# A change to a kernel

A Trainium2 kernel in raw Bass. Each change is traced through the code before it is run; then its result is given, and at the end why.

## The inputs

From the reference program:

~~~python
D_MODEL = 1024
BATCH = 1
SEQ = 512
DEPTH = 2
GRID_W = 64
CTX_LEN = 256
HEAD_DIM = 64
ROPE_BASE = 10000.0
EPS = 1e-6
NEG_INF = -1e30
ATTN_SCALE = HEAD_DIM ** -0.5
Q_BLOCK = 128
CHUNK = 128
A_GROUPS = 4
A_GROUP_DIM = 128
A_WIDTH = A_GROUPS * A_GROUP_DIM
B_HEADS = 4
B_QK_WIDTH = 2 * B_HEADS * HEAD_DIM
B_V_DIM = 2 * HEAD_DIM
B_V_WIDTH = B_HEADS * B_V_DIM
KV_START = 2 * A_WIDTH + B_QK_WIDTH
EVEN_IN = 2 * A_WIDTH + 2 * B_QK_WIDTH + B_V_WIDTH
EVEN_OUT = A_WIDTH + B_V_WIDTH
C_HEADS = 16
C_KV_HEADS = 4
C_GROUP = C_HEADS // C_KV_HEADS
WINDOW = 128
C_Q_WIDTH = C_HEADS * HEAD_DIM
C_KV_WIDTH = C_KV_HEADS * HEAD_DIM
C_IN = C_Q_WIDTH + 2 * C_KV_WIDTH
FFN_HIDDEN = ((8 * D_MODEL + 3 * 256 - 1) // (3 * 256)) * 256
N_EVEN = (DEPTH + 1) // 2
N_ODD = DEPTH // 2
ALPHA = (2 * DEPTH) ** 0.25
BETA = (8 * DEPTH) ** -0.25
LN_EPS = 1e-6
D_FF = ((math.ceil(8 * D_MODEL / 3) + 255) // 256) * 256
RWKV_HEAD = 64
D_A = 3 * D_MODEL // 4
H_A = D_A // RWKV_HEAD
def setup_inputs(seed=0):
    out = dict(first_inputs(seed))
    for name, value in second_inputs(seed + 1).items():
        if name != "x":
            out[name + "_2"] = value
    return out
def setup_inputs(seed=0):
    import zlib
    import numpy as np
    out = dict(_drawn_inputs(seed))
    spreads = {}
    factors = {'norm1_g': 8.0,
     'norm2_g': 6.718,
     'sgu_b': 3.604,
     'diff_lq1': 200.0,
     'diff_lk1': 4.423,
     'diff_lq2': 4.447,
     'diff_subln_g': 8.0,
     'odd_sink': 8.0,
     'final_g': 2.812,
     'ctx_2': 14.806,
     'ada_b_2': 5.44,
     'ev_w2_2': 8.0,
     'ev_a0_2': 8.0,
     'ev_a2_2': 6.339,
     'ev_k_k_2': 170.932,
     'ev_k_a_2': 6.936,
     'ev_r_k_2': 3.054,
     'ev_lnx_g_2': 200.0,
     'ev_lnx_b_2': 200.0,
     'ev_pool_scale_2': 37.187,
     'od_rpb_2': 64.0}
    for name, (base, spread) in spreads.items():
        noise = np.random.default_rng([zlib.crc32(name.encode()), seed]).standard_normal(out[name].shape)
        drawn = base * np.exp(spread * noise) if base else spread * noise
        out[name] = __import__('jax').numpy.asarray(drawn.astype(out[name].dtype))
    for name, factor in factors.items():
        out[name] = (out[name] * factor).astype(out[name].dtype)
    return out
~~~

## The kernel

This version passes the check below. Parts that the changes do not touch are left out, as marked.

~~~python
import math
from contextlib import ExitStack
import concourse.bass as bass
from concourse import mybir
F32 = mybir.dt.float32
F32R = mybir.dt.float32r
ALU = mybir.AluOpType
ACT = mybir.ActivationFunctionType
AX = mybir.AxisListType
P = 128
D = 1024
KC = D // P
LAT, CTX = 512, 256
TOK = LAT + CTX
HEAD = 64
# ... lines 16 to 20 left out
RING = 4
RING_SLOTS = 5
RING_FLOATS = 5632
EPS = 1e-6
GN_EPS = 64e-5
ALPHA = 4 ** 0.25
LAM_INIT = 0.8 - 0.6 * math.exp(-0.3 * 0)
SCALE = HEAD ** -0.5
RC = 64
NCH = TOK // RC
# ... lines 31 to 44 left out
PAIRCOL = {n: c for c, n in enumerate(["mu0r", "mu0k", "mu0v", "mu1r", "mu1k", "mu1v", "w0_0", "w0_1", "a0_0", "a0_1",
                                       "k_k", "k_a", "r_k", "lnx_g", "lnx_b"])}
NPAIR = len(PAIRCOL)
ROWCOL = {"lam": 0, "sink": 256, "sgu_b": 272}
NROWS = 784
class Stage:
    def __init__(self, k, name):
        self.k, self.name = k, name
# ... lines 53 to 59 left out
        self.block = self.stack.enter_context(k.nc.Block(f"{self.name}_{k.stage_no}", no_gpsimd_drain=True))
        k.stage_no += 1
        return self
    def sem(self, name):
        s = self.k.nc.alloc_semaphore(f"{self.name}_{self.k.stage_no}_{name}", num=self.ids.pop(0))
        self.mine.append(s)
        return s
    def sb(self, name, shape, dtype=F32):
        return self.k.tmp.enter_context(self.k.nc.sbuf_tensor(f"{self.name}_{self.k.stage_no}_{name}", shape, dtype))
    def clear_last(self, pool):
        if self.clear:
            pool.drain()
            pool.sem_clear(range(self.clear[0], self.clear[-1] + 1))
# ... lines 73 to 76 left out
class Feed:
    def __init__(self, k, plan, ring, name):
        self.plan, self.at = plan, 0
        self.ring = ring
        self.landed = [k.nc.alloc_semaphore(f"{name}_landed{s}") for s in range(RING_SLOTS)]
        self.used = [k.nc.alloc_semaphore(f"{name}_used{s}") for s in range(RING_SLOTS)]
        base = [0] * RING_SLOTS
        self.base = []
        for _, n, pattern in plan:
# ... lines 86 to 89 left out
        _, _, pattern = self.plan[stage]
        slot = pattern[j][0]
        before = self.base[stage][slot] + sum(1 for e in pattern[:j] if e[0] == slot)
        return slot, before, sum(1 for e in pattern if e[0] == slot)
    def issue(self, sp, stage, i, ahead=None, only=None):
        for j, (slot, src, mul, off) in enumerate(self.plan[stage][2]):
# ... lines 96 to 102 left out
            if mul is None:
                sp.dma_start(self.ring[:, slot, :], src).then_inc(self.landed[slot], 16)
# ... lines 105 to 107 left out
            sp.dma_start(self.ring[:, slot, 0:w], t).then_inc(self.landed[slot], 16)
    def program(self, sp, side=None):
        s = self.at
        n = self.plan[s][1]
        self.issue(sp, s, 0, ahead=False)
# ... lines 113 to 123 left out
    def wait(self, pe, i, j):
        slot, before, per = self.count(self.at, j)
        pe.wait_ge(self.landed[slot], 16 * per * i + 16 * (before + 1))
        return slot
    def done(self, matmul, j):
        matmul.then_inc(self.used[self.count(self.at, j)[0]], 1)
    def wait_done(self, eng, i, j):
# ... lines 131 to 143 stand in the diff
        feed = self.k.feed
        slot, before, per = feed.count(feed.at, j)
# ... lines 146 to 164 stand in the diff
        pairs = ((0, 0), (0, 1), (1, 0))
        for n, (a, b) in enumerate(pairs):
            mm = pe.matmul(dst, weights[a], values[b], start=first and n == 0, stop=last and n == 2)
        return mm
class VectorProducts:
    def __init__(self, k, st, names):
        self.k, self.names = k, names
        self.vec = st.sb("mod_vec", [P, KC, 32])
        self.zeroed, self.vec_ready = st.sem("mod_zeroed"), st.sem("mod_vec_ready")
    def scalar(self, act):
        act.wait_ge(self.zeroed, 1)
        for s, name in enumerate(self.names):
            ins = act.activation(self.vec[:, :, s], col(self.k, name, 0, KC), ACT.Silu)
        ins.then_inc(self.vec_ready, 1)
    def clear(self, dve):
        dve.memset(self.vec[:, :, :], 0.0).then_inc(self.zeroed, 1)
    def product(self, pe, acc, c, weights):
        q = c % 4
        return pe.matmul(acc[32 * q:32 * q + 32, :], self.vec[:, c, :], weights, start=c < 4, stop=c >= 4)
class ModulationProducts(VectorProducts):
    def __init__(self, k, st, names):
        super().__init__(k, st, names)
        self.pick4, self.pick = st.sb("mod_pick4", [P, 4, 2]), st.sb("mod_pick", [P, 2])
        self.pick_landed, self.pick_ready = st.sem("mod_pick_landed"), st.sem("mod_pick_ready")
    def load(self, sp):
        picked = self.k.io["ident"].rearrange("p (q r) -> p q r", q=4)[:, :, 0:2]
        sp.dma_start(self.pick4[:, :, :], picked).then_inc(self.pick_landed, 16)
    def vector(self, dve):
        self.clear(dve)
        self.add_picks(dve)
# ... lines 195 to 200 left out
    def turn(self, pe, bank, at, rows, n):
        return pe.matmul(bank[:, bass.ds(at, 2)], rows[:, n * P:(n + 1) * P], self.pick[:, :], start=True, stop=True)
class SideModulation:
    def __init__(self, k, st, names, groups=6 * D // 512, bank=6, at=0):
        self.k, self.groups = k, groups
        self.products = ModulationProducts(k, st, names)
        self.rows = st.sb("side_rows", [P, 512])
        self.rows_copied, self.turned = st.sem("side_rows_copied"), st.sem("side_turned")
        self.bank, self.acc = k.ps[:, bank, at:at + 8 * groups], k.ps[:, 7, :]
# ... lines 210 to 225 left out
    def turn(self, pe, group):
        pe.wait_ge(self.rows_copied, group + 1)
        if isinstance(group, int) and group == 0:
            pe.wait_ge(self.products.pick_ready, 1)
        for n in range(4):
            mm = self.products.turn(pe, self.bank, 8 * group + 2 * n, self.rows, n)
        mm.then_inc(self.turned, 1)
    def finish(self, dve, dst, bias):
        dve.wait_ge(self.turned, self.groups)
        both = self.bank.rearrange("p (n s) -> p n s", s=2)
        for s in range(2):
            dve.tensor_tensor(dst[:, :, s], both[:, :, s], bias, ALU.add)
def spans(tokens):
    return [(0, LAT, 0), (LAT, TOK, 1)] if tokens == TOK else [(0, LAT, 0)]
class K:
    pass
def program(nc, io, out):
    k = K()
    k.nc = nc
    k.io = io
    k.stage_no = 0
    with ExitStack() as ctx:
        def sb(name, shape):
            return ctx.enter_context(nc.sbuf_tensor(name, shape, F32))
        k.h = sb("h", [P, KC, TOK])
        k.ring_flat = sb("ring", [P, RING_FLOATS])
        k.ring = k.ring_flat[:, 0:RING_SLOTS * KC * P].rearrange("p (s w) -> p s w", s=RING_SLOTS)
        k.small = sb("small", [P, NSMALL])
        k.mod, k.mod_next = sb("mod_even", [P, 6 * KC, 2]), sb("mod_odd", [P, 6 * KC, 2])
        k.ones = sb("ones", [P, P])
# ... lines 256 to 262 stand in the diff
        k.column_mask = sb("column_mask", [P, 3, 32])
        k.pair_landed = nc.alloc_semaphore("pair_landed")
        k.bias_landed = [nc.alloc_semaphore(f"bias_landed{j}") for j in range(4)]
        k.feed = Feed(k, weight_plan(io), k.ring, "weights")
        k.side = Feed(k, side_plan(io), None, "side")
        first = max(s.num for s in k.side.used) + 1
        k.sem_pools = [range(first, first + 58), range(first + 58, first + 116)]
        k.padded = nc.dram_tensor("padded_bias", (16 * DR, PADW), F32).ap()
# ... lines 271 to 278 stand in the diff
            project_in(k, "diff_in", DIFF_WORK, 5, TOK, rope=True)
        with ExitStack() as k.tmp:
# ... lines 281 to 293 left out
        with mixer(k, True, TOK, lora=True):
# ... lines 295 to 300 left out
        project_out(k, TOK, 2, False, restore=True)
# ... lines 302 to 315 left out
class mixer:
    def __init__(self, k, split, mo_tokens, qkv=None, lora=False):
        self.k, self.split, self.mo_tokens, self.qkv, self.lora = k, split, mo_tokens, qkv, lora
    def __enter__(self):
# ... lines 320 to 328 left out
        if self.lora:
            wide = lambda name: k.mo_stack.enter_context(k.nc.sbuf_tensor(f"{name}{k.stage_no}", [P, 2, TOK], F32R))
            k.lora = (wide("lora_high"), wide("lora_low"), k.mo_stack.enter_context(k.nc.sbuf_tensor(f"lora_gate{k.stage_no}", [P, TOK], F32)))
# ... lines 332 to 334 left out
def open_mo(k, tokens):
    k.mo = k.mo_stack.enter_context(k.nc.sbuf_tensor(f"mo{k.stage_no}", [P, KC, tokens], F32))
class channel_mixer(mixer):
    def __init__(self, k, tokens):
        self.k, self.tokens = k, tokens
# ... lines 340 to 348 left out
        k.hn, k.cross = (highs[0], lows[0]), (highs[1], lows[1])
def stream_buffers(k, stack, split):
    new = lambda name, dt: stack.enter_context(k.nc.sbuf_tensor(f"{name}{k.stage_no}", [P, KC, TOK], dt))
    k.split = split
    k.hn = (new("hn_high", F32R), new("hn_low", F32R)) if split else new("hn", F32)
# ... lines 354 to 357 left out
WINDOW_WORK = [("key", [8], 0), ("key", [9], 1)] + [("q", [i], i) for i in range(8)] + [("v", [10, 11], 0)]
NEIGHBOUR_FEATURES = [(kind, [base + i], i) for i in range(8) for kind, base in (("q", 0), ("key", 8))]
NEIGHBOUR_WORK = (NEIGHBOUR_FEATURES[0:5] + [("v", [16, 17, 18, 19], 0)] + NEIGHBOUR_FEATURES[5:11] +
                  [("v", [20, 21, 22, 23], 4)] + NEIGHBOUR_FEATURES[11:16])
# ... lines 362 to 369 stand in the diff
        pairs = d[:, :, 0:(HALF - 1) * P].rearrange("(h q n) p (c w) -> h c q p n w", h=2, q=2, w=2 * P)
        singles = d.rearrange("(h n) p (c w) -> h c p n w", h=2, w=P)
# ... lines 372 to 376 left out
        source = {"g": lambda n: g[pair_chunk(n)], "u": lambda n: u[pair_chunk(n)],
                  "d": down}
# ... lines 379 to 386 stand in the diff
        out(io["odd_out"]), ffn(io["ffn_g1"], io["ffn_u1"], io["ffn_d1"]),
        ("lora", 1, [(n % 4, rw, 0, 18 + j) for n, j in enumerate(LORA_ORDER)]),
        ("rwkv_in", 1, [((1 + n) % RING, rw, 0, tile) for n, tile in enumerate(RWKV_TILES)]),
        out(io["ev_out"]), ffn(io["ffn_g2"], io["ffn_u2"], io["ffn_d2"]),
        ("neighbour", 1, [(j % RING, nw, 0, tile) for j, tile in enumerate(entry_tiles(NEIGHBOUR_WORK))]),
        out(io["od_out"]), ffn(io["ffn_g3"], io["ffn_u3"], io["ffn_d3"]),
    ]
def side_plan(io):
    late = ("late", 8, [(s, io["ada0"], 4, 16 + s) for s in range(SIDE)])
    return [late] + [("side", 1, [(s % 2, io[w], 0, s) for s in range(48)]) for w in ("ada1", "ada2", "ada3")]
def col(k, name, at=0, n=1):
    a = COL[name][0] + at
# ... lines 399 to 490 stand in the diff
    sp.wait_ge(k.bias_sem, 16)
# ... lines 492 to 503 left out
        mm = pe.matmul(k.ps[32 * i:32 * i + 32, bank, 0:q], k.ones[:, 0:32], values[:, q * i:q * (i + 1)], start=first, stop=last)
    return mm
class StreamSums:
    def __init__(self, k, st, tokens, bank, updated, base, squares=None, per=1):
        self.per = per
        self.k, self.tokens, self.bank, self.updated, self.base, self.sq = k, tokens, bank, updated, base, squares
        self.squared, self.summed = st.sem("stream_squared"), st.sem("stream_summed")
    def scalar(self, act, c):
        act.wait_ge(self.updated, self.base + self.per * (c + 1))
        if c >= len(self.sq):
            act.wait_ge(self.summed, c - len(self.sq) + 1)
        act.activation(self.sq[c % len(self.sq)], self.k.h[:, c, 0:self.tokens], ACT.Square).then_inc(self.squared, 1)
# ... lines 516 to 524 left out
    def __init__(self, k, st, tokens):
        self.k, self.n, self.q = k, tokens, tokens // 4
        self.pick, self.picks_ready = st.sb("pick", [P, 4, P], F32R), st.sem("picks_ready")
        self.factor = st.sb("factor", [P, self.q])
        self.high, self.low = st.sb("factor_high", [P, self.q], F32R), st.sb("factor_low", [P, self.q], F32R)
# ... lines 530 to 556 left out
class NormedStream:
    crosses = False
    def __init__(self, k, st, tokens, scale_at, shift_at, gain, offset=None, kept=False, context=False, by_columns=False,
                 squares=None, root_stays=False, rooted=False, bank=6, r=2, vectors=None):
        self.rooted = rooted
        self.k, self.tokens, self.normed = k, tokens, LAT if context else tokens
        self.scale_at, self.shift_at, self.gain, self.offset = scale_at, shift_at, gain, offset
        self.kept, self.context, self.by_columns = kept, context, by_columns
        self.sums = None if rooted else TokenSums(k, st, self.normed)
        if self.crosses:
            st.sb("norm_pad", [P, 2 * tokens - 4 * P - 3 * tokens // 4])
        self.sq = st.sb("norm_sq", [P, 4, tokens if self.crosses else TOK]) if squares is None else squares
# ... lines 569 to 572 left out
        self.bank, self.root = bank, region(k, r, self.normed)
        self.squared, self.summed = st.sem("norm_squared"), st.sem("norm_summed")
        self.var_ready, self.root_ready = st.sem("norm_var_ready"), st.sem("norm_root_ready")
        self.split_ready, self.spread, self.scaled = st.sem("norm_root_split"), st.sem("norm_root_spread"), st.sem("norm_stream_scaled")
        self.high_ready, self.low_ready, self.low_pool = st.sem("norm_stream_high"), st.sem("norm_stream_low"), st.sem("norm_low_pool")
        self.by_pool = () if by_columns else (2, 4, 6)
# ... lines 579 to 587 left out
    def load(self, sp):
        if self.context:
            sp.dma_start(self.k.h[:, :, LAT:TOK], self.k.io["ctx2"]).then_inc(self.landed, 16)
    def wait(self, pe, c):
        if c in self.by_pool:
            pe.wait_ge(self.low_pool, self.by_pool.index(c) + 1)
        else:
            pe.wait_ge(self.low_ready, c + 1 - sum(1 for e in self.by_pool if e < c))
    def after_split(self, pool):
        pool.wait_ge(self.split_ready, 1)
    def gpsimd(self, pool, only=None):
        k, n = self.k, self.tokens
        for c in self.by_pool if only is None else (only,):
            pool.wait_ge(self.high_ready, c + 1)
            pool.tensor_tensor(k.hn[1][:, c, 0:n], self.sq[:, c % 4, 0:n], k.hn[0][:, c, 0:n].bitcast(F32),
                               ALU.subtract).then_inc(self.low_pool, 1)
# ... lines 604 to 627 left out
    def roots(self, act):
        act.wait_ge(self.var_ready, 1)
        act.activation(self.sums.factor[:, :], self.sums.factor[:, :], ACT.Sqrt).then_inc(self.root_ready, 1)
    def high(self, act, chunks=range(KC)):
# ... lines 632 to 677 left out
        n, sums = self.normed, self.sums
# ... lines 679 to 694 left out
    def factor(self, dve, meanwhile=None):
        sums = self.sums
# ... lines 697 to 737 left out
    def keep(self, dve):
# ... lines 739 to 743 left out
        if self.context:
            ins = dve.tensor_scalar(k.h[:, :, n:TOK], k.h[:, :, n:TOK], ALPHA, None, ALU.mult)
        for c in range(KC if self.offset is not None else 0):
            ins = dve.tensor_scalar(k.h[:, c, 0:n], k.h[:, c, 0:n], self.keeps[:, 1, c:c + 1], None, ALU.add)
        ins.then_inc(self.keep_done, 1)
        dve.drain()
def rms_stream(k, st, tokens, which, layer, kind=NormedStream, **more):
    scale_at, shift_at, gain = (1, 0, "norm1") if which == "mixer" else (4, 3, "norm2")
    return kind(k, st, tokens, scale_at, shift_at, col(k, gain, layer * KC, KC), **more)
def layer_stream(k, st, tokens, which, n, kind=NormedStream, **more):
    scale_at, shift_at = (1, 0) if which == "mixer" else (4, 3)
    return kind(k, st, tokens, scale_at, shift_at, col(k, "ln_g", n * KC, KC), col(k, "ln_b", n * KC, KC), kept=True, **more)
def early_products(k, pe, norm, split, tiles):
    LAG = 2
    for step in range(KC + LAG * (len(tiles) - 1)):
        for low in range(2):
            if step < KC and low:
                norm.wait(pe, step)
            elif step < KC:
                pe.wait_ge(norm.high_ready, step + 1)
            for n, (e, dst, tokens) in enumerate(tiles):
                c = step - LAG * n
                if not 0 <= c < KC:
                    continue
                if c == 0 and low:
# ... lines 769 to 775 stand in the diff
                        pe.matmul(dst[:, a:b], split.low[:, slot, cols], values, start=False, stop=False)
                        mm = pe.matmul(dst[:, a:b], high, k.hn[1][:, c, a:b], start=False, stop=c == KC - 1)
                    else:
                        pe.matmul(dst[:, a:b], high, values, start=c == 0, stop=False)
                if c == KC - 1 and low:
                    mm.then_inc(split.products, 1)
def layer_norm(k, tokens, which, bank):
    with ExitStack() as k.tmp, Stage(k, "layernorm") as st:
        sums = TokenSums(k, st, tokens)
        sq = st.sb("sq", [P, 4, TOK])
        mean_split, mean_spread, centred = st.sem("mean_split"), st.sem("mean_spread"), st.sem("centred")
        squared, summed, var_ready, root_ready = st.sem("squared"), st.sem("summed"), st.sem("var_ready"), st.sem("root_ready")
        split_ready, spread, scaled = st.sem("split_ready"), st.sem("spread"), st.sem("scaled")
# ... lines 789 to 791 left out
        def _(pool):
            st.clear_last(pool)
        @st.block.tensor
        def _(pe):
            pe.wait_ge(mean_split, 1)
            sums.spread(pe, mean).then_inc(mean_spread, 1)
            for c in range(KC):
                pe.wait_ge(squared, c + 1)
                sums.add(pe, 1, sq[:, c % 4, 0:tokens], c == 0, c == KC - 1).then_inc(summed, 1)
            pe.wait_ge(split_ready, 1)
            sums.spread(pe, rstd).then_inc(spread, 1)
# ... lines 803 to 830 left out
def tile_products(k, pe, i, j, dst, src, tokens, split=None, chunks=range(KC), first=True, last=True, between=None):
    slot = split.wait(pe, i, j) if split else k.feed.wait(pe, i, j)
    for a, b, _ in spans(tokens):
# ... lines 834 to 849 left out
    for a, b, _ in spans(tokens):
# ... lines 851 to 854 left out
    for a, b, _ in spans(tokens):
# ... lines 856 to 859 left out
    slot = split.wait(pe, i, j)
# ... lines 861 to 870 left out
        cols = slice(c * P, (c + 1) * P)
        mm = split.products_of(pe, dst, (src[0][:, c, ts], src[1][:, c, ts]),
                               (split.high[:, slots, cols], split.low[:, slots, cols]), c == 0, c == KC - 1)
    return mm
def project_out(k, tokens, gate_at, squares, restore=False):
    with ExitStack() as k.tmp, Stage(k, "project") as st:
        split, table = Split(k, st, 2), st.sb("table", [P, 1])
        mixed = st.sb("mixed_high", [P, KC, tokens], F32R), st.sb("mixed_low", [P, KC, tokens], F32R)
        high_ready, low_ready = st.sem("mixed_high_ready"), st.sem("mixed_low_ready")
        updated, restored = st.sem("stream_updated"), st.sem("stream_restored")
        sq = st.sb("sq", [P, 2, tokens]) if squares else None
        sums = StreamSums(k, st, tokens, 6, updated, 0, [sq[:, 0, :], sq[:, 1, :]] if squares else None)
        @st.block.sync
        def _(sp):
            if restore:
                sp.dma_start(k.h[:, :, :], k.saved_h).then_inc(restored, 16)
            k.feed.program(sp)
        @st.block.gpsimd
        def _(pool):
            st.clear_last(pool)
            pool.wait_ge(low_ready, KC)
            for n in range(1, KC):
                split.write_low(pool, n // 4, n % 4)
# ... lines 894 to 952 left out
        ins = dve.scalar_tensor_tensor(out=hs, in0=region(k, r)[:, a:b], scalar=k.mod[:, bass.ds(n + gate_at * KC, 1), s],
                                       in1=hs, op0=ALU.mult, op1=ALU.add)
    return ins
class SideTurns:
    GROUPS = 6 * D // 512
    def __init__(self, k, st, names, bank):
        self.k = k
        self.products = VectorProducts(k, st, names)
        self.turned = st.sb("side_turned", [P, 512])
        self.parts = st.sb("side_parts", [P, 32 * self.GROUPS])
        self.acc_read = st.sem("side_acc_read")
        self.acc = k.ps[:, bank, :]
# ... lines 965 to 971 left out
        slot = side.wait(pe, 0, tile)
# ... lines 973 to 979 left out
        dst = self.parts[:, 32 * group:32 * group + 32].rearrange("p (b s) -> p b s", s=2)
# ... lines 981 to 1012 left out
OPERAND_AT = {name: e for e, name in enumerate(OPERANDS)}
# ... lines 1014 to 1034 left out
        row, cols = {"b11": (c, slice(0, h)), "t4": (c, slice(h, n)), "b21": (c + 4, slice(0, h)), "b22": (c + 4, slice(h, n))}[name]
# ... lines 1036 to 1076 left out
        high, low = (x[:, :, c, :] for x in self.k.cross)
# ... lines 1078 to 1082 left out
        high, low = (x[:, 0:4, self.half:self.tokens] for x in self.k.hn)
# ... lines 1084 to 1094 left out
    def __init__(self, k, st):
        self.k = k
        self.high, self.low = (st.sb(name, [P, self.SLOTS, 512], F32R) for name in ("high", "low"))
        self.sums = st.sb("sums", [P, 4, 512])
        self.products, self.high_ready, self.low_ready = st.sem("products"), st.sem("high_ready"), st.sem("low_ready")
        self.sums_ready = st.sem("sums_ready")
# ... lines 1101 to 1156 left out
    def wait(self, pe, e):
        pe.wait_ge(self.low_ready, e + 1)
        return e % self.SLOTS
# ... lines 1160 to 1226 left out
        def _(sp):
            if next_c:
                for tile in range(2):
                    side.issue(sp, side.at, 0, only=tile)
            feed.program(sp)
# ... lines 1232 to 1497 left out
            def multiply(n):
                dve.wait_ge(gated, n + 1)
                dve.tensor_tensor(gate(n), gate(n), upper[:, :], ALU.mult).then_inc(multiplied, 1)
# ... lines 1501 to 1576 left out
def project_in(k, name, work, slots, q_tokens, rope=False, more=None, stream=None):
    feed = k.feed
    T = TOK // P
# ... lines 1580 to 1593 left out
        def place(n):
            kind, _, i = work[n]
            return (k.q[:, i, :], q_tokens, SCALE) if kind == "q" else (k.key[:, i, :], TOK, 1.0)
# ... lines 1597 to 1716 left out
class PairAttention:
# ... lines 1718 to 1733 left out
    def load(self, sp):
        sp.dma_start(self.ident[:, :], self.k.io["ident"]).then_inc(self.ident_landed, 16)
# ... lines 1736 to 1809 left out
    def gpsimd(self, pool, n):
        pool.wait_ge(self.recip_ready, 2 * n + 2)
        probs = self.probs[:, n % 2, 1, self.lead:self.lead + self.steps[n]["n"]]
        pool.tensor_scalar(probs, probs, self.recip[:, n % 2, 1:2], None, ALU.mult).then_inc(self.probs_ready[1], 1)
    def scalar(self, act):
        steps = self.steps
        def exp(n, s):
# ... lines 1817 to 1819 left out
            width = self.lead + steps[n]["n"]
            act.activation(self.probs[:, n % 2, s, 0:width], self.scores[:, s, 0:width], ACT.Exp, bias=self.negmax[:, n % 2, s:s + 1], scale=-1.0,
                           accum_out=self.sums[:, n % 2, s:s + 1]).then_inc(self.exp_done, 1)
        def copy(n, s):
# ... lines 1824 to 1826 left out
            area = self.turn_area(n, s)
            act.activation(self.turned[:, n % 2, s, 0:P * len(steps[n]["blocks"])], area, ACT.Copy).then_inc(self.turned_ready, 1)
        for n in range(len(steps) + 2):
# ... lines 1830 to 1835 left out
            if 1 <= n <= len(steps):
                copy(n - 1, 0)
    def put_out(self, dve, pair, by_columns=False):
        dve.wait_ge(self.values_done, 4 * pair + 4)
        dst, src = self.k.mo[:, pair, :], self.out(pair)
# ... lines 1841 to 1855 stand in the diff
        landed = st.sem("constants_landed")
# ... lines 1857 to 1908 stand in the diff
        def _(act):
# ... lines 1910 to 1937 stand in the diff
                    dve.bn_stats(stats[:, t, g, :], v[:, t, g * P:(g + 1) * P])
                dve.drain()
                for g in range(G):
                    ins = dve.bn_aggr(mv[:, t, g, :], stats[:, t, g, :])
            ins.then_inc(var_ready, 1)
# ... lines 1943 to 1945 left out
            for g in range(G):
                for t in range(T):
                    part = v[:, t, g * P:(g + 1) * P]
                    ins = dve.tensor_scalar(part, part, mv[:, t, g, 0:1], rstd[:, t, g:g + 1], ALU.subtract, ALU.mult)
                ins.then_inc(normed, 1)
# ... lines 1951 to 1957 stand in the diff
                dve.drain()
                dve.wait_ge(u_ready, g + 1)
                dve.tensor_tensor(mo, mo, u[:, g, :], ALU.mult).then_inc(done, 1)
    feed.at += 1
def diff_attention(k):
    H, T = 4, TOK // P
    N = H * T
    FIRST = 2 * KC
    with Stage(k, "diff") as st:
# ... lines 1967 to 1970 left out
        rows, rows_landed = st.sb("rows", [P, 4 * HEAD]), st.sem("rows_landed")
        dots, lam, gain = st.sb("dots", [P, 2]), st.sb("lam", [P, 1]), st.sb("gain", [P, 1])
# ... lines 1973 to 1976 left out
        turned = st.sb("turned", [P, 2, TOK])
# ... lines 1978 to 1980 left out
        squares, scale = st.sb("squares", [P, N]), st.sb("scale", [P, N])
# ... lines 1982 to 2073 left out
            def copy(n):
                act.wait_ge(turn_done, n + 1)
                if n >= 2:
                    act.wait_ge(values_done, n - 1)
                act.activation(turned[:, n % 2, 0:units[n]["n"]], region(k, 2, units[n]["n"]), ACT.Copy).then_inc(turned_ready, 1)
# ... lines 2079 to 2167 left out
def window_attention(k):
    with Stage(k, "window") as st:
# ... lines 2170 to 2190 left out
        N = len(steps)
# ... lines 2192 to 2195 left out
        def _(sp):
            sp.dma_start(rows[:, :], k.io["rows"][ROWCOL["sink"]:ROWCOL["sink"] + 16].partition_broadcast(P)).then_inc(landed, 16)
            sp.dma_start(mask[:, :], k.io["window_mask"]).then_inc(landed, 16)
            att.load(sp)
        @st.block.gpsimd
        def _(pool):
            st.clear_last(pool)
            for n in range(N):
                att.gpsimd(pool, n)
        @st.block.tensor
        def _(pe):
            att.tensor(pe)
        @st.block.scalar
        def _(act):
            att.scalar(act)
# ... lines 2211 to 2305 left out
        def _(pe):
            att.tensor(pe)
        @st.block.scalar
        def _(act):
            att.scalar(act)
# ... lines 2311 to 2468 left out
    def __init__(self, k, st):
        self.k = k
        self.bones, self.pick = st.sb("bones", [P, P]), st.sb("pick", [P, 4, P])
        self.zeroed, self.landed = st.sem("pick_zeroed"), st.sem("bones_landed")
# ... lines 2473 to 2481 left out
    def wait(self, eng):
        eng.wait_ge(self.landed, 144)
# ... lines 2484 to 2696 left out
        def flat(t):
            return t.rearrange("p n c -> p (n c)")
# ... lines 2699 to 3454 left out
~~~

## The check

Each version is built for the chip and then run in the instruction-level simulator with its race detector on. The run must end, and the outputs must be finite and agree with the reference within bounds. A version can fail by a data race, a semaphore race, a deadlock, NaN or inf, wrong values, a read of memory that it has not written, or a refusal by the build. The simulator fills memory that was never written with NaN and refuses most reads of bytes that still belong to an earlier tile.

## Change 1, to the kernel above

~~~diff
--- before.py
+++ after.py
@@ -131,13 +131,15 @@
         slot, before, per = self.count(self.at, j)
         eng.wait_ge(self.used[slot], per * i + before + 1)
 class Split:
-    def __init__(self, k, st, slots, width=KC * P):
-        self.k, self.slots = k, slots
+    def __init__(self, k, st, slots, width=KC * P, places=None):
+        self.k, self.slots, self.places = k, slots, places
         self.high = st.sb("high", [P, slots, width], F32R)
         self.low = st.sb("low", [P, slots, width], F32R)
         self.products, self.high_ready = st.sem("products"), st.sem("high_ready")
     def start(self, pe):
         pe.sem_inc(self.products, self.slots)
+    def place(self, j):
+        return self.places[j] if self.places else j % self.slots
     def entry(self, i, j, base):
         return len(self.k.feed.plan[self.k.feed.at][2]) * i + base + j
     def write_high(self, act, i, j, base=0):
@@ -146,19 +148,19 @@
         w = feed.plan[feed.at][2][j][1].shape[2]
         act.wait_ge(feed.landed[slot], 16 * per * i + 16 * (before + 1))
         act.wait_ge(self.products, self.entry(i, j, base) + 1)
-        act.activation(self.high[:, j % self.slots, 0:w], feed.ring[:, slot, 0:w], ACT.Copy).then_inc(self.high_ready, 1)
+        act.activation(self.high[:, self.place(j), 0:w], feed.ring[:, slot, 0:w], ACT.Copy).then_inc(self.high_ready, 1)
     def write_low(self, pool, i, j, base=0):
         feed = self.k.feed
         slot, before, per = feed.count(feed.at, j)
         w = feed.plan[feed.at][2][j][1].shape[2]
         pool.wait_ge(self.high_ready, self.entry(i, j, base) + 1)
-        pool.tensor_tensor(self.low[:, j % self.slots, 0:w], feed.ring[:, slot, 0:w],
-                           self.high[:, j % self.slots, 0:w].bitcast(F32), ALU.subtract).then_inc(feed.used[slot], 1)
+        pool.tensor_tensor(self.low[:, self.place(j), 0:w], feed.ring[:, slot, 0:w],
+                           self.high[:, self.place(j), 0:w].bitcast(F32), ALU.subtract).then_inc(feed.used[slot], 1)
     def wait(self, pe, i, j):
         feed = self.k.feed
         slot, before, per = feed.count(feed.at, j)
         pe.wait_ge(feed.used[slot], per * i + before + 1)
-        return j % self.slots
+        return self.place(j)
     def wait_done(self, eng, i, j, base=0):
         eng.wait_ge(self.products, self.entry(i, j, base) + 1 + self.slots)
     def products_of(self, pe, dst, weights, values, first=True, last=True):
@@ -256,7 +258,6 @@
         k.eps = sb("eps", [P, 2])
         k.ps = ctx.enter_context(nc.psum_tensor("ps", [P, 8, 512], F32))
         k.psf = k.ps[:, :, :].rearrange("p b n -> p (b n)")
-        k.setup_sem = nc.alloc_semaphore("setup_sem")
         k.out_sem = nc.alloc_semaphore("out_sem")
         k.rows_sem = nc.alloc_semaphore("rows_sem")
         k.bias_sem, k.mask_sem = nc.alloc_semaphore("bias_sem"), nc.alloc_semaphore("mask_sem")
@@ -271,8 +272,6 @@
         k.saved_h = nc.dram_tensor("saved_h", (P, KC, TOK), F32).ap()
         k.mixed_pairs = nc.dram_tensor("mixed_pairs", (PAIRS, 4, P, TOK), F32).ap()
         k.bias_table = nc.dram_tensor("bias_table", (16, 2, 8, 8, 8, 32), F32).ap()
-        load_inputs(k)
-        modulation(k, "c", "cc", "ada_b")
         with mixer(k, True, TOK, (4, TOK, 4, 512)):
             with ExitStack() as k.tmp:
                 gating_mlp(k)
@@ -362,8 +361,6 @@
 LORA_ORDER = (3, 4, 0, 1, 2)
 RWKV_TILES = [6 * kind + i for i in range(PAIRS) for kind in (1, 0, 2)]
 def weight_plan(io):
-    def ada(w):
-        return ("modulation", 4, [(s, w, 4, s) for s in range(4)])
     def out(w):
         return ("project_out", 2, [(s, w, 4, s) for s in range(4)])
     def ffn(g, u, d):
@@ -379,8 +376,7 @@
         return ("feed", 1, [(j % RING_SLOTS, source[kind](n), None, 0) for j, (kind, n) in enumerate(FEED_TILES)])
     ew, ow, rw, nw = io["even_in"], io["odd_in"], io["ev_in"], io["od_in"]
     return [
-        ada(io["ada0"]),
-        ("gating", 1, [(j % RING, ew, 0, tile) for j, tile in enumerate((0, 4, 5, 6, 7, 1, 2, 3))]),
+        ("gating", 1, [(j % RING_SLOTS, ew, 0, tile) for j, tile in enumerate((0, 1, 2, 6, 7, 4, 5, 3))]),
         ("diff", 1, [(j % RING, ew, 0, tile) for j, tile in enumerate(entry_tiles(DIFF_WORK))]),
         out(io["even_out"]), ffn(io["ffn_g0"], io["ffn_u0"], io["ffn_d0"]),
         ("window", 1, [(j % RING, ow, 0, tile) for j, tile in enumerate(entry_tiles(WINDOW_WORK))]),
@@ -399,92 +395,12 @@
     return k.small[:, a:a + n]
 def region(k, r, n=TOK):
     return k.psf[:, 1024 * r:1024 * r + n]
-def load_inputs(k):
-    with Stage(k, "load") as st:
-        @st.block.sync
-        def _(sp):
-            for dst, src in ((k.small[:, :], k.io["small"]), (k.h[:, :, :], k.io["h0"])):
-                sp.dma_start(dst, src).then_inc(k.setup_sem, 16)
-            k.feed.issue(sp, 0, 0, ahead=True)
-            sp.wait_ge(k.setup_sem, 32)
-        @st.block.vector
-        def _(dve):
-            dve.memset(k.ones[:, :], 1.0)
-            dve.memset(k.eps[:, 0:1], EPS)
-            dve.memset(k.eps[:, 1:2], GN_EPS)
 def store(k, out):
     with Stage(k, "store") as st:
         @st.block.sync
         def _(sp):
             sp.dma_start(out, k.h[:, :, 0:LAT]).then_inc(k.out_sem, 16)
             sp.wait_ge(k.out_sem, 16)
-def modulation(k, c, cc, bias):
-    feed = k.feed
-    GROUPS = 4
-    with ExitStack() as k.tmp, Stage(k, "modulation") as st:
-        products = ModulationProducts(k, st, (c, cc))
-        rows = st.sb("rows", [P, 2, 512])
-        rows_copied, turned, group_read = st.sem("rows_copied"), st.sem("turned"), st.sem("group_read")
-        acc, outs = k.ps[:, 0:2, :], k.ps[:, 2, 0:8 * GROUPS]
-        norm = rms_stream(k, st, TOK, "mixer", 0, bank=5, r=3)
-        loaded = st.sem("stream_loaded")
-        sums = StreamSums(k, st, TOK, 5, loaded, 0, [norm.sq[:, c, :] for c in range(4)])
-        @st.block.sync
-        def _(sp):
-            products.load(sp)
-            feed.program(sp)
-        @st.block.gpsimd
-        def _(pool):
-            st.clear_last(pool)
-        @st.block.scalar
-        def _(act):
-            products.scalar(act)
-            act.sem_inc(loaded, KC)
-            for c in range(KC):
-                sums.scalar(act, c)
-            norm.scalar(act)
-        @st.block.tensor
-        def _(pe):
-            def turn(g):
-                pe.wait_ge(rows_copied, g + 1)
-                for n in range(4):
-                    mm = products.turn(pe, outs, 8 * g + 2 * n, rows[:, g % 2, :], n)
-                mm.then_inc(turned, 1)
-            pe.wait_ge(products.vec_ready, 1)
-            for g in range(GROUPS):
-                if g >= 2:
-                    pe.wait_ge(rows_copied, g - 1)
-                for j in range(RING):
-                    slot = feed.wait(pe, g, j)
-                    for c_ in range(KC):
-                        mm = products.product(pe, acc[:, g % 2, j * P:(j + 1) * P], c_, k.ring[:, slot, c_ * P:(c_ + 1) * P])
-                    feed.done(mm, j)
-                if g == 1:
-                    pe.wait_ge(products.pick_ready, 1)
-                if g > 0:
-                    turn(g - 1)
-                if g < 2:
-                    for c_ in range(4 * g, 4 * g + 4):
-                        sums.tensor(pe, c_)
-                elif g == 2:
-                    norm.tensor(pe)
-            turn(GROUPS - 1)
-        @st.block.vector
-        def _(dve):
-            products.vector(dve)
-            for g in range(GROUPS):
-                feed.wait_done(dve, g, RING - 1)
-                if g >= 2:
-                    dve.wait_ge(turned, g - 1)
-                dve.tensor_copy(rows[:, g % 2, :], acc[:, g % 2, :]).then_inc(rows_copied, 1)
-                if g == 1:
-                    dve.wait_ge(sums.summed, KC)
-                    norm.factor(dve)
-            dve.wait_ge(turned, GROUPS)
-            both = outs.rearrange("p (n s) -> p n s", s=2)
-            for s in range(2):
-                dve.tensor_tensor(k.mod[:, 0:4 * GROUPS, s], both[:, :, s], col(k, bias, 0, 4 * GROUPS), ALU.add)
-    feed.at += 1
 def pad_bias(k, sp, zeros):
     sp.dma_start(k.padded.rearrange("(p r) c -> p r c", p=120),
                  zeros[0:120, 0:PADW].unsqueeze(1).to_broadcast([120, 2, PADW])).then_inc(k.bias_sem, 16)
@@ -769,7 +685,7 @@
                     split.wait(pe, 0, e)
                 elif c == 0:
                     pe.wait_ge(split.high_ready, e + 1)
-                slot, cols = e % split.slots, slice(c * P, (c + 1) * P)
+                slot, cols = split.place(e), slice(c * P, (c + 1) * P)
                 for a, b, _ in spans(tokens):
                     high, values = split.high[:, slot, cols], k.hn[0][:, c, a:b]
                     if low:
@@ -1841,15 +1757,71 @@
         if by_columns:
             dst, src = by_groups(dst), src.rearrange("p (j r c) -> p j r c", r=8, c=8)
         dve.tensor_copy(dst, src).then_inc(self.out_read, 1)
+class FirstModulation:
+    def __init__(self, k, st):
+        self.k = k
+        self.products = ModulationProducts(k, st, ("c", "cc"))
+        self.small_landed = st.sem("small_landed")
+        self.landed = [st.sem(f"ada_landed{c}") for c in range(KC)]
+        self.multiplied, self.rows_copied, self.turned = st.sem("ada_multiplied"), st.sem("ada_rows_copied"), st.sem("ada_turned")
+        self.rows = st.sb("ada_rows", [P, 2, 2 * P])
+        flat = lambda x: x.rearrange("p c t -> p (c t)")
+        wide = [flat(k.mo[:, 4:8, :]), flat(k.q[:, :, :]), flat(k.key[:, :, :]), flat(k.v[:, :, :])]
+        places = [w[:, n * D:(n + 1) * D] for w in wide for n in range(3)]
+        self.tiles = places[0:3] + [k.ring[:, slot, :] for slot in range(2, RING_SLOTS)] + places[3:] + places[0:1]
+        self.acc, self.outs = k.ps[:, 2, :], k.ps[:, 3, 256:256 + 4 * KC]
+    def load(self, sp, c):
+        if c == KC - 1:
+            sp.wait_ge(self.multiplied, 1)
+        for j in range(2):
+            sp.dma_start(self.tiles[2 * c + j], self.k.io["ada0"][8 * j + c]).then_inc(self.landed[c], 16)
+    def area(self, c):
+        return self.acc[:, 2 * P * (c % 2):2 * P * (c % 2 + 1)]
+    def multiply(self, pe, c):
+        if c == 0:
+            pe.wait_ge(self.products.vec_ready, 1)
+        if c >= 2:
+            pe.wait_ge(self.rows_copied, c - 1)
+        pe.wait_ge(self.landed[c], 32)
+        for j in range(2):
+            for n in range(KC):
+                mm = self.products.product(pe, self.area(c)[:, j * P:(j + 1) * P], n, self.tiles[2 * c + j][:, n * P:(n + 1) * P])
+        mm.then_inc(self.multiplied, 1)
+    def copy(self, act, c):
+        act.wait_ge(self.multiplied, c + 1)
+        if c >= 2:
+            act.wait_ge(self.turned, c - 1)
+        act.activation(self.rows[:, c % 2, :], self.area(c), ACT.Copy).then_inc(self.rows_copied, 1)
+    def turn(self, pe, c):
+        if c == 0:
+            pe.wait_ge(self.products.pick_ready, 1)
+        pe.wait_ge(self.rows_copied, c + 1)
+        for j in range(2):
+            mm = self.products.turn(pe, self.outs, 4 * c + 2 * j, self.rows[:, c % 2, :], j)
+        mm.then_inc(self.turned, 1)
+    def finish(self, dve, c, gains, gain):
+        k = self.k
+        dve.wait_ge(self.turned, c + 1)
+        for j in range(2):
+            dve.tensor_scalar(k.mod[:, KC * j + c, :], self.outs[:, 4 * c + 2 * j:4 * c + 2 * j + 2],
+                              col(k, "ada_b", KC * j + c), None, ALU.add)
+        dve.drain()
+        dve.tensor_scalar(gains[:, c, :], k.mod[:, KC + c, :], 1.0, gain[:, c:c + 1], ALU.add, ALU.mult)
+        dve.drain()
 def gating_mlp(k):
     nc, feed = k.nc, k.feed
     T, G = TOK // P, 4
     with Stage(k, "gating") as st:
-        split = Split(k, st, 5)
-        norm = rms_stream(k, st, TOK, "mixer", 0, rooted=True, r=3, squares=k.mo[:, 0:4, :])
+        split = Split(k, st, 5, places=(0, 1, 4, 2, 3, 0, 1, 4))
+        mod = FirstModulation(k, st)
+        norm = rms_stream(k, st, TOK, "mixer", 0, bank=3, r=0, squares=k.mo[:, 0:4, :])
+        norm.by_pool, norm.shifts = (), k.mod[:, 0:KC, :]
+        h_landed = [st.sem(f"h_landed{n}") for n in range(4)]
+        ones_ready, loaded = st.sem("ones_ready"), st.sem("stream_loaded")
+        sums = StreamSums(k, st, TOK, 3, loaded, 0, [norm.sq[:, c, :] for c in range(4)])
         u, v = k.q, k.v
         wst = st.sb("wst", [P, G, P])
-        rows = st.sb("rows", [P, NROWS])
+        rows = mod.rows[:, :, :].rearrange("p a n -> p (a n)")
         stats = st.sb("stats", [P, T, G, 6])
         mv = st.sb("mv", [P, T, G, 2])
         rstd = st.sb("rstd", [P, T, G])
@@ -1857,52 +1829,86 @@
         u_ready, v_done, v_ready = st.sem("u_ready"), st.sem("v_done"), st.sem("v_ready")
         var_ready, root_ready = st.sem("var_ready"), st.sem("root_ready")
         normed, mixed, done = st.sem("normed"), st.sem("mixed"), st.sem("gated")
-        ENTRY = (0, 5, 6, 7)
-        U_REGION, MIX_REGION = (2, 3, 2, 3), (0, 1, 0, 1)
+        ENTRY = (0, 1, 2, 7)
+        U_REGION, MIX_REGION, V_BANK = (2, 3, 1, 3), (0, 1, 0, 1), (0, 1, 4, 5)
         @st.block.sync
         def _(sp):
+            sp.dma_start(k.small[:, :], k.io["small"]).then_inc(mod.small_landed, 16)
+            for e in range(2):
+                feed.issue(sp, 0, 0, only=e)
+            mod.products.load(sp)
+            for n in range(4):
+                sp.dma_start(k.h[:, 2 * n:2 * n + 2, :], k.io["h0"][:, 2 * n:2 * n + 2, :]).then_inc(h_landed[n], 16)
+            for c in range(KC):
+                mod.load(sp, c)
+            sp.wait_ge(mod.multiplied, 3)
+            for e in range(2, 8):
+                feed.issue(sp, 0, 0, only=e)
             sp.dma_start(wst[:, :, :], k.io["sgu_wt"]).then_inc(landed, 16)
-            sp.dma_start(rows[:, :], k.io["rows"].partition_broadcast(P)).then_inc(landed, 16)
-            feed.program(sp)
+            sp.wait_ge(mod.turned, KC)
+            sp.dma_start(rows, k.io["rows"][ROWCOL["sgu_b"]:NROWS].partition_broadcast(P)).then_inc(landed, 16)
+            feed.issue(sp, 1, 0, ahead=True)
         @st.block.gpsimd
         def _(pool):
-            st.clear_last(pool)
-            for e in range(2):
-                split.write_low(pool, 0, e)
-            for e, c in zip((2, 3, 4), norm.by_pool):
-                norm.gpsimd(pool, c)
-                split.write_low(pool, 0, e)
-            for e in range(5, 8):
+            for e in (0, 1, 7):
                 split.write_low(pool, 0, e)
         @st.block.tensor
         def _(pe):
-            def gates(g):
-                if g >= 2:
-                    pe.wait_ge(u_ready, g - 1)
-                tile_products(k, pe, 0, ENTRY[g], region(k, U_REGION[g]), k.hn, TOK, split)
+            def tile_step(n, c):
+                slot, cols, dst = split.place(ENTRY[n]), slice(c * P, (c + 1) * P), region(k, U_REGION[n])
+                pe.wait_ge(norm.high_ready, c + 1)
+                if c == 0:
+                    split.wait(pe, 0, ENTRY[n])
+                for a, b, _ in spans(TOK):
+                    high, values = split.high[:, slot, cols], k.hn[0][:, c, a:b]
+                    pe.matmul(dst[:, a:b], high, values, start=c == 0, stop=False)
+                    pe.matmul(dst[:, a:b], split.low[:, slot, cols], values, start=False, stop=False)
+                norm.wait(pe, c)
+                for a, b, _ in spans(TOK):
+                    mm = pe.matmul(dst[:, a:b], split.high[:, slot, cols], k.hn[1][:, c, a:b], start=False, stop=c == KC - 1)
+                if c == KC - 1:
+                    mm.then_inc(split.products, 1)
             def mix(g):
                 pe.wait_ge(normed, g + 1)
+                if g == 1:
+                    pe.wait_ge(u_ready, 3)
                 if g >= 2:
                     pe.wait_ge(done, g - 1)
                 for t in range(T):
                     mm = pe.matmul(region(k, MIX_REGION[g])[:, t * P:(t + 1) * P], v[:, t, g * P:(g + 1) * P], wst[:, g, :],
                                    start=True, stop=True)
                 mm.then_inc(mixed, 1)
+            def first_mixes():
+                pe.wait_ge(landed, 32)
+                mix(0)
+                mix(1)
             split.start(pe)
-            early_products(k, pe, norm, split, [(ENTRY[0], region(k, U_REGION[0]), TOK)])
-            for e in range(1, 5):
+            pe.wait_ge(ones_ready, 1)
+            for c in range(KC):
+                sums.tensor(pe, c)
+            for step in range(KC + 4):
+                if step < KC:
+                    mod.multiply(pe, step)
+                if step == 0:
+                    norm.tensor(pe)
+                if 0 <= step - 2 < KC:
+                    tile_step(0, step - 2)
+                if step < KC:
+                    mod.turn(pe, step)
+                if 0 <= step - 4 < KC:
+                    tile_step(1, step - 4)
+            tile_products(k, pe, 0, ENTRY[2], region(k, U_REGION[2]), k.hn, TOK, split)
+            for e in range(3, 7):
                 split.wait(pe, 0, e)
             for t in range(T):
+                if t == 2:
+                    pe.wait_ge(u_ready, 1)
                 if t >= 4:
                     pe.wait_ge(v_ready, t - 3)
-                wide_token_products(k, pe, k.ps[:, t % 4, :], k.hn, t, slice(1, 5), split).then_inc(v_done, 1)
+                wide_token_products(k, pe, k.ps[:, V_BANK[t % 4], :], k.hn, t, slice(0, 4), split).then_inc(v_done, 1)
             pe.sem_inc(split.products, 4)
-            gates(1)
-            gates(2)
-            pe.wait_ge(landed, 32)
-            mix(0)
-            mix(1)
-            gates(3)
+            pe.wait_ge(u_ready, 2)
+            tile_products(k, pe, 0, ENTRY[3], region(k, U_REGION[3]), k.hn, TOK, split, between=first_mixes)
             mix(2)
             mix(3)
         @st.block.scalar
@@ -1910,28 +1916,56 @@
             def gelu_u(g):
                 split.wait_done(act, 0, ENTRY[g])
                 act.activation(u[:, g, :], region(k, U_REGION[g]), ACT.Gelu).then_inc(u_ready, 1)
+            act.wait_ge(mod.small_landed, 16)
+            mod.products.scalar(act)
+            act.wait_ge(ones_ready, 1)
+            norm.sums.build(act)
             for e in range(2):
                 split.write_high(act, 0, e)
-            norm.high(act, range(0, 4))
-            for e in range(2, 4):
+            act.sem_inc(loaded, KC)
+            for c in range(KC):
+                if c % 2 == 0:
+                    act.wait_ge(h_landed[c // 2], 16)
+                sums.scalar(act, c)
+            norm.roots(act)
+            mod.copy(act, 0)
+            for c in range(KC):
+                if c + 1 < KC:
+                    mod.copy(act, c + 1)
+                else:
+                    split.write_high(act, 0, 2)
+                norm.high(act, (c,))
+            for e in range(3, 7):
                 split.write_high(act, 0, e)
-            norm.high(act, range(4, KC))
-            split.write_high(act, 0, 4)
-            split.wait_done(act, 0, 0)
-            split.write_high(act, 0, 5)
-            gelu_u(0)
+            for g in range(3):
+                gelu_u(g)
+            split.write_high(act, 0, 7)
             for t in range(T):
                 act.wait_ge(v_done, t + 1)
-                act.activation(v[:, t, :], k.ps[:, t % 4, :], ACT.Gelu).then_inc(v_ready, 1)
-            for e in (6, 7):
-                split.write_high(act, 0, e)
+                act.activation(v[:, t, :], k.ps[:, V_BANK[t % 4], :], ACT.Gelu).then_inc(v_ready, 1)
             act.wait_ge(var_ready, 1)
             act.activation(rstd[:, :, :], mv[:, :, :, 1], ACT.Sqrt, bias=k.eps[:, 0:1]).then_inc(root_ready, 1)
-            for g in range(1, G):
-                gelu_u(g)
+            gelu_u(3)
         @st.block.vector
         def _(dve):
-            norm.vector(dve)
+            dve.memset(k.ones[:, :], 1.0)
+            dve.memset(k.eps[:, 0:1], EPS)
+            dve.memset(k.eps[:, 1:2], GN_EPS).then_inc(ones_ready, 1)
+            mod.products.vector(dve)
+            dve.wait_ge(mod.small_landed, 16)
+            for n in range(4):
+                dve.wait_ge(h_landed[n], 16)
+            dve.wait_ge(sums.summed, KC)
+            norm.factor(dve)
+            dve.wait_ge(norm.spread, 1)
+            for c in range(KC):
+                mod.finish(dve, c, norm.gains, norm.gain)
+                norm.scale(dve, c)
+                if c:
+                    norm.low(dve, c - 1)
+            norm.low(dve, KC - 1)
+            for e in range(2, 7):
+                split.write_low(dve, 0, e)
             for t in range(T):
                 dve.wait_ge(v_ready, t + 1)
                 for g in range(G):
@@ -1951,7 +1985,7 @@
             dve.wait_ge(landed, 32)
             for g in range(G):
                 dve.wait_ge(mixed, g + 1)
-                bias = rows[:, ROWCOL["sgu_b"] + g * P:ROWCOL["sgu_b"] + (g + 1) * P]
+                bias = rows[:, g * P:(g + 1) * P]
                 mo = k.mo[:, g, :]
                 dve.tensor_tensor(mo.rearrange("p (t c) -> p t c", t=T), region(k, MIX_REGION[g]).rearrange("p (t c) -> p t c", t=T),
                                   bias.unsqueeze(1).to_broadcast([P, T, P]), ALU.add)
~~~

### Trace

1. The hunks in order.
 - `Split` gains `places`, and `place(j)` replaces `j % self.slots`.
 - `setup_sem`, the load stage and the modulation stage go. The plan loses its first entry. The gating pattern becomes tiles (0,1,2,6,7,4,5,3) over five ring slots.
 - `early_products` uses `place`.
 - `FirstModulation` is new: 16 weight tiles parked in `mo[4:8]`, ring slots 2-4, q, key and v. It has `acc` in bank 2, `outs` in bank 3 at columns 256-287, and `ada_rows` of 512 floats.
 - `gating_mlp` is rewritten: entries, PSUM regions, norm now not rooted (bank 3, root in banks 0-1), `rows` aliased to `ada_rows`, no `clear_last`.

2. Do the places match the tiles? Entries 3,4,5,6 hold tiles 6,7,4,5 at places 2,3,0,1. So `slice(0, 4)` reads tiles 4,5,6,7 in order. `ENTRY = (0, 1, 2, 7)` gives tiles 0,1,2,3 for u. Correct.

3. Place reuse. `start` sets products to 5. Entry 5 (place 0, after e0) waits 6, and e0's last matmul makes 6. Entry 6 (place 1) waits 7, made by e1. Entry 7 (place 4, after e2) waits 8, made by e2. `sem_inc(split.products, 4)` makes 12, and e7 makes 13. `gelu_u(3)` waits 7+1+5 = 13. Could the sequencer's inc of 4 meet the wait for 8 early? It follows `pe.wait_ge(v_ready, t - 3)`, and v_ready comes after write_high(7) and gelu_u(2) on ScalarE. Closed.

4. Ring. Entries 0..7 take slots 0,1,2,3,4,0,1,2. Low writes split between pool (0,1,7) and VectorE (2..6). high_ready rises in order 0,1,2,3..6,7, so each `entry + 1` wait names its own write. Slot 2's used is raised by e2 and then e7, whose DMA follows e2's use if `issue` waits as its left-out lines must for other stages. That part is not printed.

5. Modulation tiles: 3 + 3 + 9 + 1 = 16. Each wide buffer is 3072 floats, three tiles; the passing gating code indexes six token rows of 512 in v. Tile 15 reuses tile 0, and `load` waits `multiplied` 1 for c = 7. Ring slots 2-4 hold tiles 3,4,5 (groups 1,2,2), and SP waits `multiplied` 3 before entries 2 and up. gelu into u and v comes after entry 0 completes, which is issued after multiply(7). Squares use `mo[0:4]`, disjoint from `mo[4:8]`. Closed.

6. Initialisation without the old stages. `ones` and `eps` are raised through `ones_ready`; ScalarE and TensorE wait for it. `small` is waited for by ScalarE and VectorE. h is waited for by pairs on ScalarE and fully on VectorE. `loaded` is raised by 8 on ScalarE. `k.mod` columns 0-15 are written by `finish` for c = 0..7, j = 0,1, with drains before `gains` and before scale. ada0 tiles 8j+c match output chunks 8j+c. The arithmetic (mod + 1) * gain is as expected.

7. Deadlock check. At step s PE does multiply(s), then tile_step(0, s-2), which needs low(s-2), then turn(s). VectorE does low(c-1) in iteration c, after finish(c), which needs turn(c). For s = 2: low(0) needs finish(1), hence turn(1), issued at step 1. high(0) needs copy(1), hence multiply(1), also done. For s = 7: low(5) needs turned 7, i.e. turn(6), and high(5) needs copy(6). Issued earlier. The first step's norm.tensor waits on factor work that depends only on earlier sums. No cycle. The tail: SP waits `turned` 8 before `rows`, and mixes wait `landed` 32 later.

8. `rows` alias: 784 - 272 = 512 floats, equal to `ada_rows`. Its DMA follows all eight turns, which follow all copies. The read index `g * P` matches. Closed.

9. Bank 2, two halves. Does multiply(c+1) write while copy(c) reads? turn(c) waits `rows_copied` c+1 before multiply(c+1) is issued. Ordered, and `start` clearing the bank's bits hits only finished groups.

10. Bank 3. Sums end before factor reads, and turn(0) follows norm.tensor's wait on the split factor. For s ≥ 2, turn(s) follows low(s-2), which follows finish(s-1). For s = 1 there is no tile step: turn(1) waits only `rows_copied` 2, from copy(1), which does not wait for finish(0). So turn(1) writes columns 260-263 with nothing ordering it after VectorE's read of 256-259. The bytes differ, but the bank and quadrants are shared. PSUM per the Trainium skill raises a collision only when both engines touch bank × quadrant at the same time. Between turn(0) and turn(1) stand sixteen matmuls of 128 columns and a ScalarE copy, while finish(0) needs two tiny reads right after turn(0), VectorE being idle by then. An overlap is not expected in time; a purely order-based bank check could object.

11. Other regions. Entry 2 uses banks 2-3 after low(7), hence after finish(7). v uses banks 0,1,4,5, with `u_ready` 1 before t = 2 and `v_ready` from t = 4. gelu_u(1) frees banks 6-7 before e7 via `u_ready` 2. mix(1) in banks 2-3 waits `u_ready` 3. Closed.

12. Space. Growth is ada_rows 2048, vec 1024, picks about 40 and token sums 2048 + 3·768 = 4352 bytes, less rows 3136: about 4.3 KB. The printed buffers: h 24576, ring 22528, hn 49152, mo 24576, q/key/v 36864, split 40960, wst 2048, statistics 864, global small ones 1672, plus 7464 new: 210,704. That leaves about 2,100 bytes below about 212,800 for `small` and the unprinted ones; NSMALL is left out, so no total forms. Semaphores: about 46 of 58.

13. Weighing. Counts, places, aliases and order all close. The riskiest access is turn(1) against finish(0) in bank 3. Its bytes are disjoint, and multiply(1) with copy(1) separates the two in time. A second doubt is the tight space. The forecast is a pass, with a bank conflict as the main alternative.

Verdict before the run: it passes the check (chance of passing: 63 in 100).

### Result

The version failed with a data race.

~~~text
PsumBankConflict: PSUM bank conflict (core 0): PE WRITE(ps) and the earlier DVE READ(ps) both use PSUM bank 3, partitions 0-31, and nothing orders them: the earlier instruction is DVE instruction #13 and engine PE is only synchronized with DVE instructions through #11.
Prior Instruction I-901 : DVE TensorScalarPtr out=[dt.float32@mod_even_set+16:[[96, 128], [1, 2]]] in=[dt.float32@ps_set+1794:[[4096, 128], [1, 2]], dt.float32@small_set+40:[[337, 128], [1, 1]]] op0=AluOpType.add reverse0=False op1=AluOpType.bypass reverse1=False apply_transpose=False is_tensor_scalar_addr=False is_scalar_tensor_tensor=False is_tensor_tensor_scan=False negate_second_output=False 
Current Instruction I-201 :  PE Matmult wait:S[gating_1_ada_rows_copied]>=2 out=[dt.float32@ps_set+1796:[[4096, 128], [1, 2]]] in=[dt.float32@gating_1_mod_pick_set:[[2, 128], [1, 2]], dt.float32@gating_1_ada_rows_set+256:[[512, 128], [1, 128]]] start_tensor_calc=True stop_tensor_calc=True tile_size=(128, 128) tile_position=(0, 0) 
~~~

## Trying a fix

Step 10 found this: PE's write at `ps` offset 1796 is `turn(1)`, column 260; DVE instruction #13 reads offset 1794, column 258, in `finish(0)` with j = 1. PE waits only for `rows_copied` 2. A semaphore raised by the read supplies the missing order.

~~~diff
--- before.py
+++ after.py
@@ -1765,4 +1765,5 @@
         self.landed = [st.sem(f"ada_landed{c}") for c in range(KC)]
         self.multiplied, self.rows_copied, self.turned = st.sem("ada_multiplied"), st.sem("ada_rows_copied"), st.sem("ada_turned")
+        self.outs_read = st.sem("ada_outs_read")
         self.rows = st.sb("ada_rows", [P, 2, 2 * P])
         flat = lambda x: x.rearrange("p c t -> p (c t)")
@@ -1797,4 +1798,6 @@
             pe.wait_ge(self.products.pick_ready, 1)
         pe.wait_ge(self.rows_copied, c + 1)
+        if c:
+            pe.wait_ge(self.outs_read, c)
         for j in range(2):
             mm = self.products.turn(pe, self.outs, 4 * c + 2 * j, self.rows[:, c % 2, :], j)
@@ -1804,6 +1807,7 @@
         dve.wait_ge(self.turned, c + 1)
         for j in range(2):
-            dve.tensor_scalar(k.mod[:, KC * j + c, :], self.outs[:, 4 * c + 2 * j:4 * c + 2 * j + 2],
-                              col(k, "ada_b", KC * j + c), None, ALU.add)
+            ins = dve.tensor_scalar(k.mod[:, KC * j + c, :], self.outs[:, 4 * c + 2 * j:4 * c + 2 * j + 2],
+                                    col(k, "ada_b", KC * j + c), None, ALU.add)
+        ins.then_inc(self.outs_read, 1)
         dve.drain()
         dve.tensor_scalar(gains[:, c, :], k.mod[:, KC + c, :], 1.0, gain[:, c:c + 1], ALU.add, ALU.mult)
~~~

Each `turn(c)` now follows both reads of `finish(c - 1)`. That finish needs only `turn(c - 1)` and earlier chunks' work, all issued before, so no cycle forms. The next increment follows the wait through `turned`. One semaphore joins about 46 of 58, and no SBUF is added. The main risk is a later fault that the stop at `turn(1)` hid, such as in the unprinted lines of `issue` or in the next stage. Chance of passing: 77 in 100.

The patched version passed the check.

The pass confirms that the missing order was the fault. The `outs_read` waits cure it; from `turn(2)` on, `norm.wait` already gave that order. PE gives up the freedom to run `turn(1)` beside `finish(0)`. Waiting for `norm.high_ready` 1 before `turn(1)` would likely do too, but that rests on left-out lines of `high` and `scale`. The patched version was not run on a chip.

## Why change 1 failed

The rule is from the Trainium skill's PSUM page: guard by bank and quadrant, not by address. Before the change, `modulation` read `outs` only after `dve.wait_ge(turned, GROUPS)`, when no turn was left to write that bank. On a chip, by that page, `PSUM_COLLISION` is raised only if the two accesses coincide; the distance between the turns makes that unlikely, but nothing excludes it.

The trace in hindsight. Step 10 had the exact pair and waved it through: "An overlap is not expected in time; a purely order-based bank check could object." It let estimated durations stand in for a wait, although the check runs with a race detector on, and that detector looks for ordering.

The printed code settled it: `finish` had no `then_inc`, and the wait in `turn(1)` was fed through ScalarE by `copy(1)`, which waits for nothing from VectorE. Step 13 repeated the error. It said that "order" closes, which step 10 had already contradicted for this pair, and it again leaned on `multiply(1)` and `copy(1)` to separate the accesses in time.

The doubt about space in step 12 came to nothing. Its sum of 210,704 bytes holds, and the message's row length of 337 floats for `small` adds 1348 bytes, inside the about 2,100 left.

To carry over. When a change turns one final PSUM read into a read per chunk, check that every later PE write to the same bank and quadrants is ordered after the previous chunk's read, the first trips of a staggered loop included; disjoint columns and expected timing are not an order.
